# A change to a kernel

A Trainium2 kernel in Tile. Each change is traced through the code before it is run; then its result is given, and at the end why.

## The inputs

From the reference program:

~~~python
D_MODEL = 2048
BATCH = 1
SEQ = 1024
DEPTH = 1
GRID_W = 64
CTX_LEN = 256
N_MIXERS = 2
N_HEADS = 16
HEAD_DIM = D_MODEL // N_HEADS
NA_MAX_ROWS = 8
NA_COLS = 16
CONV_WIDTH = 3
N_EXPERTS = 16
EC_FACTOR = 2
D_FF_EXPERT = D_MODEL // 2
N_MOD = 6
RMS_EPS = 1e-6
NEG_INF = -1e30
N_CONV_LAYERS = (DEPTH + N_MIXERS - 1) // N_MIXERS
N_NA_LAYERS = DEPTH // N_MIXERS
kernel_name = "hybrid_shortconv_natten_ecmoe_dit"
_drawn_inputs = setup_inputs
def setup_inputs(seed: int = 0) -> dict:
    key = jax.random.key(seed)
    ks = jax.random.split(key, 20)
    D, F, E = D_MODEL, D_FF_EXPERT, N_EXPERTS
    nrm = jax.random.normal
    return {
        'x': nrm(ks[0], (BATCH, SEQ, D), jnp.float32),
        'c': nrm(ks[1], (BATCH, D), jnp.float32),
        'ctx': nrm(ks[2], (BATCH, CTX_LEN, D), jnp.float32),
        'c_ctx': nrm(ks[3], (D,), jnp.float32),
        'w_ada': nrm(ks[4], (DEPTH, D, N_MOD * D), jnp.float32) * (0.5 * D ** -0.5),
        'b_ada': nrm(ks[5], (DEPTH, N_MOD * D), jnp.float32) * 0.01,
        'norm_g': 1.0 + 0.02 * nrm(ks[6], (DEPTH, 2, D), jnp.float32),
        'conv_w_in': nrm(ks[7], (N_CONV_LAYERS, D, 3 * D), jnp.float32) * D ** -0.5,
        'conv_w': nrm(ks[8], (N_CONV_LAYERS, CONV_WIDTH, D), jnp.float32) * CONV_WIDTH ** -0.5,
        'conv_w_out': nrm(ks[9], (N_CONV_LAYERS, D, D), jnp.float32) * D ** -0.5,
        'attn_w_qkv': nrm(ks[10], (N_NA_LAYERS, D, 3 * D), jnp.float32) * D ** -0.5,
        'attn_w_out': nrm(ks[11], (N_NA_LAYERS, D, D), jnp.float32) * D ** -0.5,
        'attn_rpb': 0.1 * nrm(ks[12], (N_NA_LAYERS, N_HEADS, 2 * NA_MAX_ROWS - 1, 2 * NA_COLS - 1), jnp.float32),
        'w_router': nrm(ks[13], (DEPTH, D, E), jnp.float32) * D ** -0.5,
        'w1': nrm(ks[14], (DEPTH, E, D, F), jnp.float32) * D ** -0.5,
        'w3': nrm(ks[15], (DEPTH, E, D, F), jnp.float32) * D ** -0.5,
        'w2': nrm(ks[16], (DEPTH, E, F, D), jnp.float32) * F ** -0.5,
        'final_g': 1.0 + 0.02 * nrm(ks[17], (D,), jnp.float32),
    }
def setup_inputs(seed=0):
    import zlib
    import numpy as np
    out = dict(_drawn_inputs(seed))
    spreads = {}
    factors = {'b_ada': 3.645, 'norm_g': 3.933, 'final_g': 2.823}
    for name, (base, spread) in spreads.items():
        noise = np.random.default_rng([zlib.crc32(name.encode()), seed]).standard_normal(out[name].shape)
        drawn = base * np.exp(spread * noise) if base else spread * noise
        out[name] = __import__('jax').numpy.asarray(drawn.astype(out[name].dtype))
    for name, factor in factors.items():
        out[name] = (out[name] * factor).astype(out[name].dtype)
    return out
~~~

## The kernel

This version passes the check below. Parts that the changes do not touch are left out, as marked.

~~~python
from contextlib import ExitStack
import concourse.bass as bass
import concourse.tile as tile
from concourse import mybir
from concourse._compat import with_exitstack
F32 = mybir.dt.float32
F32R = mybir.dt.float32r
BF16 = mybir.dt.bfloat16
I32 = mybir.dt.int32
AF = mybir.ActivationFunctionType
OP = mybir.AluOpType
AX = mybir.AxisListType
P = 128
N = 1024
D = 2048
E = 16
F = 1024
CAP = 128
NC_ = N // P
KD = D // P
KF = F // P
EPS = 1e-6
NSLOT = 41
def dram(t, offset, *dims):
    return bass.AP(tensor=t.tensor, offset=t.offset + offset, ap=[list(d) for d in dims])
@with_exitstack
def hybrid_layer(ctx: ExitStack, tc: tile.TileContext, x, c, w_ada, b_ada, norm_g, w_in, w_conv, w_out,
                 w_router, w1, w3, w2, final_g, out):
# ... lines 29 to 31 left out
    consts = ctx.enter_context(tc.tile_pool(name="consts", bufs=1))
    slots = ctx.enter_context(tc.tile_pool(name="slots", bufs=NSLOT))
    scratch = ctx.enter_context(tc.tile_pool(name="scratch", bufs=1, space=bass.MemoryType.DRAM))
    psum = ctx.enter_context(tc.tile_pool(name="psum", bufs=2, space=bass.MemoryType.PSUM))
    ctx.enter_context(tc.manual_schedule())
    def slot(dtype=F32, name="s"):
        return slots.tile([P, 1024], dtype, name=name, tag="s")
    def acc_bank():
        return psum.tile([P, 512], F32, name="acc", tag="acc", bufs=6)
    def tr_bank():
        return psum.tile([P, 512], F32, name="tr", tag="tr", bufs=2)
    mm = nc.tensor.matmul
    def v3(t, b=128):
        return t.rearrange("p (a b) -> p a b", b=b)
    def split(raw, hi=None, lo=None):
        hi = slot(F32R, "hi") if hi is None else hi
        lo = slot(F32R, "lo") if lo is None else lo
        nc.scalar.copy(hi, raw)
        nc.vector.tensor_sub(lo, raw, hi.bitcast(F32))
        return hi, lo
    def rsqrt(y, v, t):
        nc.scalar.activation(y, v, AF.Sqrt)
        nc.vector.reciprocal(y, y)
        nc.vector.tensor_mul(t, y, y)
        nc.vector.tensor_mul(t, t, v)
        nc.vector.tensor_scalar(t, t, -0.5, 1.5, op0=OP.mult, op1=OP.add)
        nc.vector.tensor_mul(y, y, t)
    ident = consts.tile([P, P], F32, name="ident")
    iot = consts.tile([P, P], F32, name="iot")
    nc.gpsimd.iota(iot, pattern=[[1, P]], base=0, channel_multiplier=-1, allow_small_or_imprecise_dtypes=True)
    nc.vector.tensor_scalar(ident, iot, 0.0, None, op0=OP.is_equal)
    before = consts.tile([P, P], BF16, name="before")
    nc.vector.tensor_scalar(before, iot, 0.0, None, op0=OP.is_gt)
    ones_b = consts.tile([P, P], BF16, name="ones_b")
    nc.vector.memset(ones_b, 1.0)
    ones = consts.tile([P, 1], F32, name="ones")
    nc.vector.memset(ones, 1.0)
    slot_ids = iot
# ... lines 70 to 92 stand in the diff
    S1 = consts.tile([P, KD], F32, name="S1")
    G2 = consts.tile([P, KD], F32, name="G2")
    S2 = consts.tile([P, KD], F32, name="S2")
    def w4(name):
        return wp.tile([P, 1024], F32, name=name, tag="w4", bufs=6)
    ada1_acc, ada1_raw = {}, {}
    def load_ada1(i):
# ... lines 100 to 110 stand in the diff
            nc.sync.dma_start(v3(t, 256), dram(w_ada, q * 4 * P * 6 * D + m * D + g * 256,
                                               [6 * D, P], [P * 6 * D, 4], [1, 256]))
            ada1_raw[i].append(t)
    def load_win(h):
        n, half = divmod(h, 2)
        j, part = divmod(n, 3)
        col = (2, 1, 0)[part] * D + j * P
        t = slot(name="wraw")
        nc.sync.dma_start(v3(t), dram(w_in, half * 8 * P * 3 * D + col, [3 * D, P], [P * 3 * D, 8], [1, P]))
        return t
# ... lines 121 to 135 stand in the diff
        whl[h] = split(raws.pop(h))
    def conv_in_mm(banks, h, k8, first, last):
        whi, wlo = whl[h]
        k = (h % 2) * 8 + k8
        ws, wl = whi[:, k8 * P:(k8 + 1) * P], wlo[:, k8 * P:(k8 + 1) * P]
        for i, (w, hh) in enumerate(((ws, hhi[k]), (ws, hlo[k]), (wl, hhi[k]))):
# ... lines 142 to 200 stand in the diff
    ada_raw, ada_acc = {}, {}
    def ada_load(i):
        if i >= len(ada_loads):
            return
        u, kk = ada_loads[i]
        m, q = ada_units[u]
        col = m * D + q * 512
        if kk == 0:
            a = wp.tile([P, 512], F32, name="ada_acc")
            nc.gpsimd.memset(a, 0.0)
            nc.gpsimd.dma_start(a[0:1], dram(b_ada, col, [512, 1], [1, 512]))
            ada_acc[u] = a
        t = w4("ada_raw").rearrange("p (a b) -> p a b", b=512)
        nc.sync.dma_start(t, dram(w_ada, kk * 2 * P * 6 * D + col, [6 * D, P], [P * 6 * D, 2], [1, 512]))
        ada_raw[i] = t
    def ada_use(i):
        if i < 0 or i >= len(ada_loads):
            return
        u, kk = ada_loads[i]
        m, q = ada_units[u]
        t, a = ada_raw.pop(i), ada_acc[u]
        for r in range(2):
            k = 2 * kk + r
            nc.vector.scalar_tensor_tensor(a, t[:, r], silu_c[:, k:k + 1], a, op0=OP.mult, op1=OP.add)
        if kk < 7:
            return
        ps = tr_bank()
        if m in (2, 5):
            mm(ps[0:1], ones, a, start=True, stop=True)
            row = a[0:1]
            nc.scalar.copy(row, ps[0:1])
            nc.gpsimd.dma_start(mods[(m == 5):(m == 5) + 1, q * 512:(q + 1) * 512], row)
        else:
            for i in range(4):
                mm(ps[:, i:i + 1], a[:, i * P:(i + 1) * P], ones, start=True, stop=True)
            s = slice(4 * q, 4 * q + 4)
            if m == 3:
                nc.vector.tensor_copy(S2[:, s], ps[:, :4])
            else:
                nc.vector.scalar_tensor_tensor(G2[:, s], ps[:, :4], 1.0, ng2[:, s], op0=OP.add, op1=OP.mult)
    zd = scratch.tile([KD, P, N], F32, name="zd")
    conv = {}
    def evac(n):
        j, part = divmod(n, 3)
        bk = banks.pop(n)
        if part == 0:
            u = w4("u")
            for b in range(2):
                nc.scalar.copy(u[:, b * 512:(b + 1) * 512], bk[b])
            conv[j] = u
        elif part == 1:
            u = conv[j]
            for b in range(2):
                s = slice(b * 512, (b + 1) * 512)
                nc.vector.tensor_mul(u[:, s], bk[b], u[:, s])
            t = w4("cv")
            nc.vector.tensor_scalar(t, u, wc(1, j), None, op0=OP.mult)
            nc.vector.scalar_tensor_tensor(t[:, 1:], u[:, :N - 1], wc(0, j), t[:, 1:], op0=OP.mult, op1=OP.add)
            nc.vector.scalar_tensor_tensor(t[:, :N - 1], u[:, 1:], wc(2, j), t[:, :N - 1], op0=OP.mult, op1=OP.add)
# ... lines 260 to 269 left out
        raws[h] = load_win(h)
# ... lines 271 to 279 left out
    def wo_load():
# ... lines 281 to 283 left out
        pt, q, kp = wo_seq[i]
# ... lines 285 to 288 left out
    def wo_split():
# ... lines 290 to 292 left out
        wo[wo_seq[i]] = split(wraw.pop(i))
        wo_n[1] += 1
    def z_load(pt, kp):
        t = slot(name="zraw")
        nc.sync.dma_start(v3(t, 512),
                          zd[2 * kp:2 * kp + 2, :, pt * 512:(pt + 1) * 512].rearrange("k p t -> p k t"))
        zraw[pt, kp] = t
    def z_split(pt, kp):
        zhl[pt, kp] = split(zraw.pop((pt, kp)))
    def x_load(pt, q):
        xq_t[pt, q] = []
        for i in range(2):
            t = slot(name="xq")
            nc.sync.dma_start(v3(t, 512), dram(x, (pt * 4 + 2 * i) * P * D + q * 512, [D, P], [P * D, 2], [1, 512]))
            xq_t[pt, q].append(t)
    pre = []
    for kp in range(7):
        pre.append((lambda kp=kp: z_load(0, kp)))
        if kp:
            pre.append((lambda kp=kp: z_split(0, kp - 1)))
        if kp in (1, 2, 3, 4):
            pre.append(wo_load)
        if kp in (4, 5):
            pre.append(wo_split)
    pre.append(lambda: z_split(0, 6))
    pre.append(lambda: x_load(0, 0))
# ... lines 319 to 322 left out
    for h in range(6, NH):
        n, half = divmod(h, 2)
        if h + LA < NH:
            raws[h + LA] = load_win(h + LA)
        for _ in range(2):
# ... lines 328 to 330 left out
        if h + 2 < NH:
            win_split(h + 2)
        if half == 0:
            banks[n] = [acc_bank(), acc_bank()]
        for k8 in range(8):
            conv_in_mm(banks[n], h, k8, half == 0 and k8 == 0, half == 1 and k8 == 7)
            if h >= LAST:
                for _ in range(2):
                    if pre:
                        pre.pop(0)()
        whl.pop(h)
        if half:
            evac(n)
    while pre:
        pre.pop(0)()
    z_load(0, 7)
    work.close()
# ... lines 348 to 354 stand in the diff
    for k in range(KD):
        mm(ps[:, :E], S2[:, k:k + 1].to_broadcast([P, P]), wr[:, k], start=k == 0, stop=k == KD - 1)
    rbias = consts.tile([P, E], F32, name="rbias")
    nc.vector.tensor_copy(rbias, ps[:, :E])
    g1b = big.tile([P, D], F32, name="g1b", bufs=1)
    nc.gpsimd.dma_start(g1b, mods[0:1].to_broadcast([P, D]))
    x1d = scratch.tile([N, D], F32, name="x1d")
    accd = scratch.tile([N, D], F32, name="accd")
    def out_mm(bank, ch, q, k):
        pt, i = divmod(ch, 4)
        zh, zl = zhl[pt, k // 2]
        wh, wl = wo[pt, q, k // 2]
        zs = slice((k % 2) * 512 + i * P, (k % 2) * 512 + (i + 1) * P)
        ws = slice((k % 2) * 512, (k % 2 + 1) * 512)
        mm(bank, zh[:, zs], wh[:, ws], start=k == 0, stop=False)
        mm(bank, zh[:, zs], wl[:, ws], start=False, stop=False)
        mm(bank, zl[:, zs], wh[:, ws], start=False, stop=k == KD - 1)
    ss2 = consts.tile([P, NC_, 4], F32, name="ss2")
    r2 = consts.tile([P, NC_], F32, name="r2")
    aff = consts.tile([P, NC_, E], F32, name="aff")
    lg = consts.tile([P, E], F32, name="lg")
    sm = consts.tile([P, 4], F32, name="sm")
    lbank = {}
    def xblock(ch, q):
        pt, i = divmod(ch, 4)
        return xq_t[pt, q][i // 2][:, (i % 2) * 512:(i % 2 + 1) * 512]
    def out_evac(bank, ch, q):
        t = big.tile([P, 512], F32, name="tmp")
        nc.vector.tensor_mul(t, bank, g1b[:, q * 512:(q + 1) * 512])
        xq = xblock(ch, q)
        nc.vector.tensor_add(xq, t, xq)
        nc.scalar.activation(t, xq, AF.Square, accum_out=ss2[:, ch, q:q + 1])
    def x1_store(pt, q):
        for i in range(2):
            for dst in (x1d, accd):
                r0 = (pt * 4 + 2 * i) * P
                nc.gpsimd.dma_start(dst[r0:r0 + 2 * P, q * 512:(q + 1) * 512].rearrange("(c p) d -> p c d", p=P),
                                    v3(xq_t[pt, q][i], 512))
# ... lines 393 to 412 stand in the diff
        nc.vector.tensor_reduce(sm[:, 0:1], ss2[:, ch], axis=AX.X, op=OP.add)
        nc.vector.tensor_scalar(sm[:, 0:1], sm[:, 0:1], 1.0 / D, EPS, op0=OP.mult, op1=OP.add)
        rsqrt(r, sm[:, 0:1], sm[:, 1:2])
        nc.vector.scalar_tensor_tensor(lg, lbank[pt][:, i0 * E:(i0 + 1) * E], r, rbias, op0=OP.mult, op1=OP.add)
        nc.vector.tensor_reduce(sm[:, 2:3], lg, axis=AX.X, op=OP.max)
        nc.vector.tensor_scalar(lg, lg, sm[:, 2:3], None, op0=OP.subtract)
        nc.scalar.activation(lg, lg, AF.Exp, accum_out=sm[:, 3:4])
        nc.vector.reciprocal(sm[:, 3:4], sm[:, 3:4])
        nc.vector.tensor_scalar(aff[:, ch], lg, sm[:, 3:4], None, op0=OP.mult)
    def wo_ready(key):
        while key not in wo:
            wo_load()
            wo_split()
    todo = []
    pt1 = []
    for pt in range(2):
        for q in range(4):
            if q < 3:
                x_load(pt, q + 1)
            elif pt == 0:
                x_load(1, 0)
            if pt == 1 and q == 3:
                break
            bk = [acc_bank() for _ in range(4)]
            for k in range(KD):
                if k % 2 == 0:
                    if pt == 0 and q == 0 and k == 14:
                        z_split(0, 7)
                    wo_ready((pt, q, k // 2))
                    wo_load()
# ... lines 443 to 450 stand in the diff
                        zhl.pop((0, k // 2))
                        z_load(1, k // 2)
                        if k > 1:
                            z_split(1, k // 2 - 1)
            if pt == 0 and q == 3:
                z_split(1, 7)
            if pt == 1 and q == 0:
                for i in range(4):
                    softmax(i)
            for i in range(4):
                out_evac(bk[i], 4 * pt + i, q)
# ... lines 462 to 474 stand in the diff
    def c_load():
# ... lines 476 to 482 stand in the diff
        nload[0] += 1
    def c_split():
# ... lines 485 to 491 stand in the diff
        if c0 == 0:
            rows_e[e] = slot(name="arow")
        for b in range(c0 // 4, (c1 + 3) // 4):
            lo, hi = max(c0, 4 * b), min(c1, 4 * b + 4)
            ps = tr_bank()
            for ch in range(lo, hi):
                nc.tensor.transpose(ps[:, (ch - 4 * b) * P:(ch - 4 * b + 1) * P],
                                    aff[:, ch, e:e + 1].to_broadcast([P, P]), ident)
            nc.scalar.copy(rows_e[e][:, lo * P:hi * P], ps[:, (lo - 4 * b) * P:(hi - 4 * b) * P])
    def rank_part(e, src, t0, t1):
        if e not in rank_ps:
            rank_ps[e] = acc_bank()
            rank_n[e] = 0
        ps, row = rank_ps[e], rows_e[e]
        a = aff[:, src, e:e + 1]
        g = mp.tile([P, N + P], BF16, name="cmp")
        m = min(max(src + 1, t0), t1)
        if m > t0:
            nc.vector.tensor_scalar(g[:, t0 * P:m * P], row[:, t0 * P:m * P], a, None, op0=OP.is_lt)
        if t1 > m:
            nc.vector.tensor_scalar(g[:, m * P:t1 * P], row[:, m * P:t1 * P], a, None, op0=OP.is_le)
        own = t0 <= src < t1
        if own:
            nc.vector.scalar_tensor_tensor(g[:, N:], row[:, src * P:(src + 1) * P], a, before,
                                           op0=OP.is_equal, op1=OP.mult)
        todo_mm = [(t, g[:, t * P:(t + 1) * P]) for t in range(t0, t1)]
        if own:
            todo_mm.append((src, g[:, N:]))
        def count():
            for t, w in todo_mm:
                mm(ps[:, t:t + 1], w, ones_b[:, :1], start=rank_n[e] == 0, stop=True, skip_group_check=True)
                rank_n[e] += 1
        rank_todo.append(count)
    rank_todo = []
    def rank_flush():
        while rank_todo:
            rank_todo.pop(0)()
    K = 20
    for i in range(4):
        ch = 4 + i
        bank = acc_bank()
        for k in range(KD):
            if i == 0 and k % 2 == 0:
                wo_ready((1, 3, k // 2))
# ... lines 536 to 544 stand in the diff
            if i == 3 and k >= 6:
                rank_flush()
                if k - 6 < 7:
                    rank_part(0, k - 6, 0, 7)
            if i == 3 and k % 2 == 1:
                wo.pop((1, 3, k // 2))
                zhl.pop((1, k // 2))
                for _ in range(3):
                    if nload[0] < K:
                        c_load()
# ... lines 555 to 561 stand in the diff
    aux = consts.tile([P, NC_, E, 3], F32, name="aux")
    tok = consts.tile([P, NC_], F32, name="tok")
    nc.gpsimd.iota(tok, pattern=[[P, NC_]], base=0, channel_multiplier=1, allow_small_or_imprecise_dtypes=True)
# ... lines 565 to 575 stand in the diff
        for k in range(NC_):
            mm(ps[:, :3], oh[:, k * P:(k + 1) * P], aux[:, k, e], start=k == 0, stop=k == NC_ - 1)
        inf = mp.tile([P, 4], F32, name="inf")
        nc.vector.tensor_copy(inf[:, :3], ps[:, :3])
        idx = mp.tile([P, 1], I32, name="idx")
        nc.vector.tensor_copy(idx, inf[:, 0:1])
        info[e] = (inf, idx)
    def rowsbuf():
        return fin.tile([P, D], F32, name="rowsbuf", bufs=2)
    def gather(e):
        idx = info[e][1]
        g = rowsbuf()
        nc.gpsimd.indirect_dma_start(out=g, out_offset=None, in_=x1d[:, :],
                                     in_offset=bass.IndirectOffsetOnAxis(ap=idx[:, :1], axis=0))
        xg[e] = g
# ... lines 591 to 614 stand in the diff
    for c_ in range(7):
        rank_part(0, c_, 7, 8)
        rank_flush()
    select(0)
    p2.close()
    fin = ctx.enter_context(tc.tile_pool(name="fin", bufs=1))
    g2b = fin.tile([P, D], F32, name="g2b")
# ... lines 622 to 704 stand in the diff
    import numpy as np
    import concourse.bacc as bacc
    from concourse.bass_utils import run_bass_kernel_spmd
    nc = bacc.Bacc("TRN2", target_bir_lowering=False, num_devices=1)
    arrays, args = {}, []
    for name in _INS:
        a = np.ascontiguousarray(inputs[name])
        arrays[name] = a
        args.append(nc.dram_tensor(name, a.shape, mybir.dt.from_np(a.dtype), kind="ExternalInput").ap())
    o = nc.dram_tensor("out", (1, N, D), F32, kind="ExternalOutput").ap()
    with tile.TileContext(nc) as tc:
        hybrid_layer(tc, *args, o)
    r = run_bass_kernel_spmd(nc, [arrays], core_ids=[0])
    return r.results[0]["out"]
~~~

## The check

Each version is built for the chip and then run in the instruction-level simulator with its race detector on. The run must end, and the outputs must be finite and agree with the reference within bounds. A version can fail by a data race, a semaphore race, a deadlock, NaN or inf, wrong values, a read of memory that it has not written, or a refusal by the build. The simulator fills memory that was never written with NaN and refuses most reads of bytes that still belong to an earlier tile. Tile gives a tile its slot at its first write; tiles of one tag take their slots in the order in which the code first writes them, while other ready work may be reordered; a deadlock over slots is found when the kernel is built.

## Change 1, to the kernel above

~~~diff
--- before.py
+++ after.py
@@ -70,23 +70,28 @@
     nc.gpsimd.iota(slot_ids, pattern=[[1, P]], base=0, channel_multiplier=0, allow_small_or_imprecise_dtypes=True)
     work = ctx.enter_context(ExitStack())
     wp = work.enter_context(tc.tile_pool(name="work", bufs=2))
-    rows = slot(name="rows")[:96, :P]
+    rows = slot(name="rows")[:, :P]
     nc.scalar.dma_start(rows[0:16], dram(c, 0, [P, 16], [1, P]))
     nc.scalar.dma_start(rows[16:48], dram(norm_g, 0, [P, 32], [1, P]))
     nc.scalar.dma_start(rows[48:96], dram(w_conv, 0, [P, 48], [1, P]))
+    nc.scalar.dma_start(rows[96:128], dram(b_ada, 0, [P, 32], [1, P]))
     xcol = []
     for j in range(KD):
         t = slot(name="xcol")
         nc.sync.dma_start(v3(t), dram(x, j * P, [D, P], [P * D, NC_], [1, P]))
         xcol.append(t)
     wr = consts.tile([P, KD, E], F32, name="wr")
+    nc.scalar.dma_start(wr, dram(w_router, 0, [E, P], [P * E, KD], [1, E]))
     ps = tr_bank()
-    nc.tensor.transpose(ps[:, :96], rows, ident[:96, :96])
-    cols = consts.tile([P, 96], F32, name="cols")
-    nc.vector.tensor_copy(cols, ps[:, :96])
+    nc.tensor.transpose(ps[:, :P], rows, ident)
+    cols = consts.tile([P, P], F32, name="cols")
+    nc.vector.tensor_copy(cols, ps[:, :P])
     silu_c = consts.tile([P, KD], F32, name="silu_c")
     nc.scalar.activation(silu_c, cols[:, 0:16], AF.Silu)
     ng1, ng2 = cols[:, 16:32], cols[:, 32:48]
+    ba1 = cols[:, 96:112]
+    nc.vector.tensor_scalar(cols[:, 112:128], cols[:, 112:128], 1.0, None, op0=OP.add)
+    ba2 = cols[:, 112:128]
     def wc(i, j):
         return cols[:, 48 + 16 * i + j:49 + 16 * i + j]
     G1 = consts.tile([P, KD], F32, name="G1")
@@ -100,11 +105,6 @@
         if i >= 32:
             return
         g, q = divmod(i, 4)
-        if q == 0:
-            acc = wp.tile([P, 2, 256], F32, name="ada_acc")
-            nc.gpsimd.memset(acc, 0.0)
-            nc.gpsimd.dma_start(acc[0:1], dram(b_ada, g * 256, [2 * D, 1], [D, 2], [1, 256]))
-            ada1_acc[g] = acc
         ada1_raw[i] = []
         for m in range(2):
             t = w4("wa")
@@ -121,15 +121,35 @@
     for i in range(3):
         load_ada1(i)
     ss = consts.tile([P, KD, NC_], F32, name="ss")
+    xT_t = []
     for j in range(KD):
+        t = slot(name="xT")
+        for b in range(2):
+            ps = tr_bank()
+            for i in range(4):
+                nc.tensor.transpose(ps[:, i * P:(i + 1) * P], xcol[j][:, (4 * b + i) * P:(4 * b + i + 1) * P], ident)
+            nc.scalar.copy(t[:, b * 512:(b + 1) * 512], ps)
+        xT_t.append(t)
         sq = slot(name="sq")
-        nc.scalar.activation(sq, xcol[j], AF.Square)
+        if j % 3 == 2:
+            nc.scalar.activation(sq, xcol[j], AF.Square)
+        else:
+            nc.gpsimd.tensor_tensor(sq, xcol[j], xcol[j], op=OP.mult)
         nc.vector.tensor_reduce(ss[:, j], v3(sq), axis=AX.X, op=OP.add)
-    st = consts.tile([P, 4, NC_], F32, name="st")
-    rstd = consts.tile([P, NC_], F32, name="rstd")
+        xcol[j] = None
+    st = consts.tile([P, 3, NC_], F32, name="st")
     nc.vector.tensor_reduce(st[:, 0], ss.rearrange("p j c -> p c j"), axis=AX.X, op=OP.add)
     nc.vector.tensor_scalar(st[:, 1], st[:, 0], 1.0 / D, EPS, op0=OP.mult, op1=OP.add)
-    rsqrt(rstd, st[:, 1], st[:, 2])
+    rsqrt(st[:, 0], st[:, 1], st[:, 2])
+    rrow = slot(name="rrow")
+    for b in range(2):
+        ps = tr_bank()
+        for i in range(4):
+            nc.tensor.transpose(ps[:, i * P:(i + 1) * P],
+                                st[:, 0, 4 * b + i:4 * b + i + 1].to_broadcast([P, P]), ident)
+        nc.scalar.copy(rrow[:, b * 512:(b + 1) * 512], ps)
+    for j in range(KD):
+        nc.gpsimd.tensor_tensor(xT_t[j], xT_t[j], rrow, op=OP.mult)
     raws, whl = {}, {}
     hhi, hlo = [None] * KD, [None] * KD
     def win_split(h):
@@ -142,59 +162,79 @@
             for b in range(2):
                 mm(banks[b], w, hh[:, b * 512:(b + 1) * 512], start=first and i == 0, stop=last and i == 2)
     banks = {n: [acc_bank(), acc_bank()] for n in range(3)}
-    hw = {}
-    def conv_group(g):
-        half = g // 4
+    def conv_k(k):
         for n in range(3):
-            for k8 in (2 * (g % 4), 2 * (g % 4) + 1):
-                conv_in_mm(banks[n], 2 * n + half, k8, g == 0 and k8 == 0, g == 7 and k8 == 7)
+            conv_in_mm(banks[n], 2 * n + k // 8, k % 8, k == 0, k == KD - 1)
+    def ada1_dve(i):
+        g, q = divmod(i, 4)
+        acc = ada1_acc[g]
+        for kk in range(3):
+            k = 4 * q + kk
+            for m in range(2):
+                w = v3(ada1_raw[i][m], 256)[:, kk]
+                if k == 0:
+                    nc.vector.tensor_scalar(acc[:, m], w, silu_c[:, k:k + 1], None, op0=OP.mult)
+                else:
+                    nc.vector.scalar_tensor_tensor(acc[:, m], w, silu_c[:, k:k + 1], acc[:, m],
+                                                   op0=OP.mult, op1=OP.add)
+    ada1_ps = {}
+    def ada1_pe(i):
+        g, q = divmod(i, 4)
+        if q == 0:
+            ada1_ps[g] = tr_bank()
+        ps = ada1_ps[g]
+        k = 4 * q + 3
+        for m in range(2):
+            w = v3(ada1_raw[i][m], 256)[:, 3]
+            for b in range(2):
+                mm(ps[:, 2 * m + b:2 * m + b + 1], w[:, b * P:(b + 1) * P], silu_c[:, k:k + 1],
+                   start=q == 0 and m == 0 and b == 0, stop=False, skip_group_check=True)
+    def hT(j):
+        th = slot(name="hT")
+        hi, lo = slot(F32R, "hi"), slot(F32R, "lo")
+        nc.scalar.activation(hi, xT_t[j], AF.Identity, bias=S1[:, j:j + 1], scale=G1[:, j:j + 1])
+        nc.scalar.activation(th, xT_t[j], AF.Identity, bias=S1[:, j:j + 1], scale=G1[:, j:j + 1])
+        xT_t[j] = None
+        hhi[j], hlo[j] = hi, lo
+        return lambda: nc.vector.tensor_sub(lo, th, hi.bitcast(F32))
+    for n in range(3):
+        raws[2 * n] = load_win(2 * n)
+    lo_todo = []
     for g in range(8):
-        if g == 0:
-            for n in range(3):
-                raws[2 * n] = load_win(2 * n)
-        acc = ada1_acc.pop(g)
+        ada1_acc[g] = wp.tile([P, 2, 256], F32, name="ada_acc")
         for q in range(4):
-            ts = ada1_raw.pop(4 * g + q)
-            for kk in range(4):
-                k = 4 * q + kk
-                for m in range(2):
-                    nc.vector.scalar_tensor_tensor(acc[:, m], v3(ts[m], 256)[:, kk], silu_c[:, k:k + 1], acc[:, m],
-                                                   op0=OP.mult, op1=OP.add)
-            load_ada1(4 * g + q + 3)
-        ps = tr_bank()
+            i = 4 * g + q
+            ada1_dve(i)
+            ada1_pe(i)
+            load_ada1(i + 3)
+            if lo_todo and q < 2:
+                lo_todo.pop(0)()
+            if g == 1 and q == 0:
+                for n in range(3):
+                    win_split(2 * n)
+            if g == 5 and q == 0:
+                for n in range(3):
+                    win_split(2 * n + 1)
+            if g and q in (1, 2):
+                conv_k(2 * (g - 1) + q - 1)
+                if 2 * (g - 1) + q - 1 == 7:
+                    for n in range(3):
+                        whl.pop(2 * n)
+                        raws[2 * n + 1] = load_win(2 * n + 1)
+        acc, ps = ada1_acc.pop(g), ada1_ps.pop(g)
         for m in range(2):
-            for i in range(2):
-                mm(ps[:, 2 * m + i:2 * m + i + 1], acc[:, m, i * P:(i + 1) * P], ones, start=True, stop=True)
+            for b in range(2):
+                mm(ps[:, 2 * m + b:2 * m + b + 1], acc[:, m, b * P:(b + 1) * P], ones, start=False, stop=True,
+                   skip_group_check=True)
         d2 = slice(2 * g, 2 * g + 2)
-        nc.vector.scalar_tensor_tensor(G1[:, d2], ps[:, 2:4], 1.0, ng1[:, d2], op0=OP.add, op1=OP.mult)
-        nc.vector.tensor_copy(S1[:, d2], ps[:, 0:2])
-        for j in (2 * g, 2 * g + 1):
-            xs = slot(name="xs")
-            nc.gpsimd.tensor_tensor(v3(xs), v3(xcol[j]), rstd[:, :, None].to_broadcast([P, NC_, P]), op=OP.mult)
-            t = xs
-            for b in range(2):
-                ps = tr_bank()
-                for i in range(4):
-                    nc.tensor.transpose(ps[:, i * P:(i + 1) * P], xs[:, (4 * b + i) * P:(4 * b + i + 1) * P], ident)
-                hw[b] = ps
-            th = slot(name="hT")
-            for b in range(2):
-                nc.scalar.activation(th[:, b * 512:(b + 1) * 512], hw[b], AF.Identity,
-                                     bias=S1[:, j:j + 1], scale=G1[:, j:j + 1])
-            hhi[j], hlo[j] = split(th)
-        if g == 0:
-            for n in range(3):
-                win_split(2 * n)
-        if g:
-            conv_group(g - 1)
-        if g == 3:
-            for n in range(3):
-                raws[2 * n + 1] = load_win(2 * n + 1)
-        if g == 4:
-            for n in range(3):
-                whl.pop(2 * n)
-                win_split(2 * n + 1)
-    conv_group(7)
+        nc.vector.tensor_add(S1[:, d2], ps[:, 0:2], ba1[:, d2])
+        nc.vector.tensor_add(G1[:, d2], ps[:, 2:4], ba2[:, d2])
+        nc.vector.tensor_mul(G1[:, d2], G1[:, d2], ng1[:, d2])
+        lo_todo += [hT(2 * g), hT(2 * g + 1)]
+    for f in lo_todo:
+        f()
+    conv_k(14)
+    conv_k(15)
     mods = scratch.tile([2, D], F32, name="mods")
     ada_units = [(m, q) for m in (2, 3, 4, 5) for q in range(4)]
     ada_loads = [(u, kk) for u in range(len(ada_units)) for kk in range(8)]
@@ -348,7 +388,6 @@
     mp = ctx.enter_context(tc.tile_pool(name="moe", bufs=2))
     p2 = ctx.enter_context(ExitStack())
     big = p2.enter_context(tc.tile_pool(name="big", bufs=2))
-    nc.scalar.dma_start(wr, dram(w_router, 0, [E, P], [P * E, KD], [1, E]))
     wrp = consts.tile([P, KD, E], F32, name="wrp")
     nc.vector.tensor_tensor(wrp, wr, G2[:, :, None].to_broadcast([P, KD, E]), op=OP.mult)
     ps = tr_bank()
@@ -393,20 +432,29 @@
     def x1_store_one(ch, q):
         for dst in (x1d, accd):
             nc.gpsimd.dma_start(dst[ch * P:(ch + 1) * P, q * 512:(q + 1) * 512], xblock(ch, q))
-    def out_router(ch, q):
-        pt, i0 = divmod(ch, 4)
+    def out_transpose(ch, q):
         xq = xblock(ch, q)
         ps = tr_bank()
         for i in range(4):
             nc.tensor.transpose(ps[:, i * P:(i + 1) * P], xq[:, i * P:(i + 1) * P], ident)
         xT = big.tile([P, 512], F32, name="x1T")
         nc.scalar.copy(xT, ps)
+        return xT
+    def out_logits(ch, q, xT):
+        pt, i0 = divmod(ch, 4)
         if pt not in lbank:
             lbank[pt] = acc_bank()
         for i in range(4):
             k = 4 * q + i
             mm(lbank[pt][:, i0 * E:(i0 + 1) * E], xT[:, i * P:(i + 1) * P], wrp[:, k],
                start=ch % 4 == 0 and k == 0, stop=k == KD - 1, skip_group_check=True)
+    log_todo = []
+    def router_step():
+        if log_todo:
+            out_logits(*log_todo.pop(0))
+        if todo:
+            t = todo.pop(0)
+            log_todo.append((*t, out_transpose(*t)))
     def softmax(ch):
         pt, i0 = divmod(ch, 4)
         r = r2[:, ch:ch + 1]
@@ -443,8 +491,8 @@
                     wo_split()
                 for i in range(4):
                     out_mm(bk[i], 4 * pt + i, q, k)
-                if todo and k % 3 == 2:
-                    out_router(*todo.pop(0))
+                if k % 3 == 2:
+                    router_step()
                 if k % 2 == 1:
                     wo.pop((pt, q, k // 2))
                     if pt == 0 and q == 3:
@@ -462,13 +510,22 @@
                 todo.append((4 * pt + i, q))
             x1_store(pt, q)
     chunks = []
-    for e in range(E):
+    def up_chunks(e):
         for k in range(KD):
-            chunks.append((w1, e * D * F + k * P * F, F))
-            chunks.append((w3, e * D * F + k * P * F, F))
+            chunks.append((w1, e * D * F + k * P * F, F, k in NAT))
+            chunks.append((w3, e * D * F + k * P * F, F, k in NAT))
+    def down_chunks(e):
         for hf in range(2):
             for k in range(KF):
-                chunks.append((w2, e * F * D + k * P * D + hf * 1024, D))
+                chunks.append((w2, e * F * D + k * P * D + hf * 1024, D, False))
+    NAT = (1, 3, 5, 7)
+    up_chunks(0)
+    for e in range(1, E):
+        up_chunks(e)
+        down_chunks(e - 1)
+    down_chunks(E - 1)
+    def is_nat(i):
+        return chunks[i][3]
     craw, chl = {}, {}
     nload = [0]
     nsplit = [0]
@@ -476,7 +533,7 @@
         i = nload[0]
         if i >= len(chunks):
             return
-        src, off, stride = chunks[i]
+        src, off, stride, _ = chunks[i]
         t = slot(name="craw")
         nc.sync.dma_start(t, dram(src, off, [stride, P], [1, 1024]))
         craw[i] = t
@@ -485,7 +542,8 @@
         i = nsplit[0]
         if i >= len(chunks):
             return
-        chl[i] = split(craw.pop(i))
+        if not is_nat(i):
+            chl[i] = split(craw.pop(i))
         nsplit[0] += 1
     rows_e, rank_ps, rank_n = {}, {}, {}
     def rank_rows(e, c0, c1):
@@ -536,9 +594,9 @@
                 wo_load()
                 wo_split()
             out_mm(bank, ch, 3, k)
-            if todo and k % 3 == 2:
-                out_router(*todo.pop(0))
-                if i and not todo:
+            if k in (2, 3, 5, 8, 11) if i == 0 else k in (2, 4):
+                router_step()
+                if i and k == 4:
                     softmax(ch - 1)
             if i == 3 and k == 5:
                 rank_rows(0, 0, 7)
@@ -555,7 +613,8 @@
         out_evac(bank, ch, 3)
         x1_store_one(ch, 3)
         todo.append((ch, 3))
-    out_router(*todo.pop(0))
+    router_step()
+    router_step()
     softmax(7)
     while nload[0] < K:
         c_load()
@@ -565,11 +624,12 @@
     nc.gpsimd.tensor_copy(aux[:, :, :, 0], tok[:, :, None].to_broadcast([P, NC_, E]))
     nc.gpsimd.tensor_copy(aux[:, :, :, 1], aff)
     nc.gpsimd.tensor_copy(aux[:, :, :, 2], r2[:, :, None].to_broadcast([P, NC_, E]))
-    info, xg, xT = {}, {}, {}
+    info, xg, oh_t = {}, {}, {}
     def select(e):
         pos = mp.tile([P, NC_], F32, name="pos")
         nc.vector.tensor_copy(pos, rank_ps.pop(e)[:, :NC_])
         oh = slot(name="oh")
+        oh_t[e] = oh
         nc.vector.tensor_tensor(v3(oh), slot_ids[:, None, :].to_broadcast([P, NC_, P]),
                                 pos[:, :, None].to_broadcast([P, NC_, P]), op=OP.is_equal)
         ps = tr_bank()
@@ -591,24 +651,95 @@
     def gathered(e):
         g = xg[e]
         nc.vector.tensor_scalar(g, g, info[e][0][:, 2:3], None, op0=OP.mult)
-    def xe_half(e, hf):
+    xe = {}
+    def xe_part(e, b):
+        if b == 0:
+            xe[e] = [[slot(name="xe"), slot(F32R, "hi"), slot(F32R, "lo")] for _ in range(2)]
+        t, hi, lo = xe[e][b // 2]
         g = xg[e]
-        t = slot(name="xe")
-        for b in range(2):
-            ps = tr_bank()
-            for i in range(4):
-                k = 8 * hf + 4 * b + i
-                nc.tensor.transpose(ps[:, i * P:(i + 1) * P], g[:, k * P:(k + 1) * P], ident)
-            for i in range(4):
-                k = 8 * hf + 4 * b + i
-                nc.scalar.activation(t[:, (4 * b + i) * P:(4 * b + i + 1) * P], ps[:, i * P:(i + 1) * P],
-                                     AF.Identity, bias=S2[:, k:k + 1], scale=G2[:, k:k + 1])
-        xT.setdefault(e, []).append(split(t))
-    def use_chunk(i, banks, sh, sl, first, last):
+        ps = tr_bank()
+        for i in range(4):
+            k = 4 * b + i
+            nc.tensor.transpose(ps[:, i * P:(i + 1) * P], g[:, k * P:(k + 1) * P], ident)
+        for i in range(4):
+            k = 4 * b + i
+            s = slice((k % 8) * P, (k % 8 + 1) * P)
+            nc.scalar.activation(t[:, s], ps[:, i * P:(i + 1) * P], AF.Identity, bias=S2[:, k:k + 1],
+                                 scale=G2[:, k:k + 1])
+        s = slice((b % 2) * 512, (b % 2 + 1) * 512)
+        split(t[:, s], hi[:, s], lo[:, s])
+    def use_chunk(i, banks, sf, sh, sl, first, last):
+        if is_nat(i):
+            w = craw.pop(i)
+            for b in range(2):
+                mm(banks[b], sf, w[:, b * 512:(b + 1) * 512], start=first, stop=last)
+            return
         wh, wl = chl.pop(i)
         for w, a, f, l in ((wh, sh, first, False), (wl, sh, False, False), (wh, sl, False, last)):
             for b in range(2):
                 mm(banks[b], a, w[:, b * 512:(b + 1) * 512], start=f, stop=l)
+    hmid, hT2 = {}, {}
+    def gate_up(e, ab, ub):
+        hm = slot(name="hm")
+        for b in range(2):
+            s = slice(b * 512, (b + 1) * 512)
+            nc.scalar.activation(hm[:, s], ab[b], AF.Silu)
+            nc.vector.tensor_mul(hm[:, s], ub[b], hm[:, s])
+        hmid[e] = hm
+    def hid_part(e, b):
+        if b == 0:
+            hT2[e] = (slot(F32R, "hh"), slot(F32R, "hl"))
+        hh, hl = hT2[e]
+        hm = hmid[e]
+        ps = tr_bank()
+        for i in range(4):
+            nc.tensor.transpose(ps[:, i * P:(i + 1) * P], hm[:, (4 * b + i) * P:(4 * b + i + 1) * P], ident)
+        s = slice(b * 512, (b + 1) * 512)
+        nc.scalar.copy(hh[:, s], ps)
+        nc.vector.tensor_sub(hl[:, s], ps, hh[:, s].bitcast(F32))
+    step = [0]
+    SL = 3
+    def next_chunk():
+        i = step[0]
+        step[0] += 1
+        while nsplit[0] <= min(i + SL, len(chunks) - 1):
+            c_split()
+        if nload[0] - i < K:
+            c_load()
+        return i
+    def seg_up(e, hooks):
+        ab = [acc_bank() for _ in range(2)]
+        ub = [acc_bank() for _ in range(2)]
+        for k in range(KD):
+            t, xh, xl = xe[e][k // 8]
+            s = slice((k % 8) * P, (k % 8 + 1) * P)
+            for bk in (ab, ub):
+                use_chunk(next_chunk(), bk, t[:, s], xh[:, s], xl[:, s], k == 0, k == KD - 1)
+            for f in hooks.get(k, ()):
+                f()
+        xe.pop(e)
+        gate_up(e, ab, ub)
+    def seg_down(e, hooks, emit):
+        hh, hl = hT2[e]
+        for hf in range(2):
+            yb = [acc_bank() for _ in range(2)]
+            for k in range(KF):
+                s = slice(k * P, (k + 1) * P)
+                use_chunk(next_chunk(), yb, None, hh[:, s], hl[:, s], k == 0, k == KF - 1)
+                for f in hooks.get(8 * hf + k, ()):
+                    f()
+            emit(hf, yb)
+        hT2.pop(e)
+    def y_evac(e, y, hf, yb):
+        for b in range(2):
+            s = slice(hf * 1024 + b * 512, hf * 1024 + (b + 1) * 512)
+            nc.vector.scalar_tensor_tensor(y[:, s], yb[b], info[e][0][:, 1:2], g2b[:, s], op0=OP.mult, op1=OP.mult)
+    def down_scatter(e, hooks):
+        y = rowsbuf()
+        seg_down(e, hooks, lambda hf, yb: y_evac(e, y, hf, yb))
+        nc.gpsimd.indirect_dma_start(out=accd[:, :],
+                                     out_offset=bass.IndirectOffsetOnAxis(ap=info[e][1][:, :1], axis=0),
+                                     in_=y, in_offset=None, compute_op=OP.add)
     rank_rows(0, 7, 8)
     rank_part(0, 7, 0, 8)
     rank_flush()
@@ -622,83 +753,91 @@
     gather(0)
     nc.gpsimd.dma_start(g2b, mods[1:2].to_broadcast([P, D]))
     gathered(0)
+    for b in range(4):
+        xe_part(0, b)
+    def up_hooks(e):
+        h = {k: [] for k in range(KD)}
+        if e < E:
+            h[0].append(lambda: rank_rows(e, 0, NC_))
+            for k in range(NC_ + 1):
+                h[k].append(rank_flush)
+                if k < NC_:
+                    h[k].append(lambda k=k: rank_part(e, k, 0, NC_))
+            h[9] += [lambda: select(e), lambda: gather(e)]
+            h[14].append(lambda: gathered(e))
+        return h
+    h = up_hooks(1)
+    seg_up(0, h)
+    for b in range(4):
+        xe_part(1, b)
+    h = up_hooks(2)
+    h[2].append(lambda: hid_part(0, 0))
+    h[3].append(lambda: hid_part(0, 1))
+    seg_up(1, h)
+    for e in range(E - 2):
+        h = {k: [] for k in range(16)}
+        h[3].append(lambda: hid_part(e + 1, 0))
+        h[4].append(lambda: hid_part(e + 1, 1))
+        for b in range(4):
+            h[7 + 2 * b].append(lambda b=b: xe_part(e + 2, b))
+        down_scatter(e, h)
+        seg_up(e + 2, up_hooks(e + 3))
+    L = E - 1
+    oht = slot(F32R, "oht")
+    h = {k: [] for k in range(16)}
+    h[3].append(lambda: hid_part(L, 0))
+    h[4].append(lambda: hid_part(L, 1))
+    def oht_part(b):
+        ps = tr_bank()
+        for i in range(4):
+            nc.tensor.transpose(ps[:, i * P:(i + 1) * P], oh_t[L][:, (4 * b + i) * P:(4 * b + i + 1) * P], ident)
+        nc.scalar.copy(oht[:, b * 512:(b + 1) * 512], ps)
+    h[6].append(lambda: oht_part(0))
+    h[7].append(lambda: oht_part(1))
+    down_scatter(L - 1, h)
+    fg = [slot(name="fg") for _ in range(2)]
     for hf in range(2):
-        xe_half(0, hf)
-    c_split()
-    c_split()
-    step = [0]
-    def next_chunk():
-        c_load()
-        c_split()
-        i = step[0]
-        step[0] += 1
-        return i
-    for e in range(E):
-        ab = [acc_bank() for _ in range(2)]
-        ub = [acc_bank() for _ in range(2)]
-        for k in range(KD):
-            xh, xl = xT[e][k // 8]
-            s = slice((k % 8) * P, (k % 8 + 1) * P)
-            for bk in (ab, ub):
-                use_chunk(next_chunk(), bk, xh[:, s], xl[:, s], k == 0, k == KD - 1)
-            if e + 1 < E:
-                if k == 0:
-                    rank_rows(e + 1, 0, NC_)
-                rank_flush()
-                if k < NC_:
-                    rank_part(e + 1, k, 0, NC_)
-                if k == 8:
-                    select(e + 1)
-                    gather(e + 1)
-                if k == 14:
-                    gathered(e + 1)
-        xT.pop(e)
-        hm = slot(name="hm")
+        nc.scalar.dma_start(fg[hf], dram(final_g, hf * 1024, [0, P], [1, 1024]))
+    res = {}
+    def res_load(ch):
+        res[ch] = [slot(name="fin") for _ in range(2)]
+        for hf in range(2):
+            nc.sync.dma_start(res[ch][hf], accd[ch * P:(ch + 1) * P, hf * 1024:(hf + 1) * 1024])
+    sf = consts.tile([P, NC_, 8], F32, name="sf")
+    y = rowsbuf()
+    yhl = {}
+    def combine(ch, hf):
+        yh, yl = yhl[hf]
+        o = oht[:, ch * P:(ch + 1) * P]
+        bk = [acc_bank() for _ in range(2)]
         for b in range(2):
             s = slice(b * 512, (b + 1) * 512)
-            nc.scalar.activation(hm[:, s], ab[b], AF.Silu)
-            nc.vector.tensor_mul(hm[:, s], ub[b], hm[:, s])
-        if e + 1 < E:
-            for hf in range(2):
-                xe_half(e + 1, hf)
-        hh, hl = slot(F32R, "hh"), slot(F32R, "hl")
+            mm(bk[b], o, yh[:, s], start=True, stop=False)
+            mm(bk[b], o, yl[:, s], start=False, stop=True)
+        t = res[ch][hf]
         for b in range(2):
-            ps = tr_bank()
-            for i in range(4):
-                nc.tensor.transpose(ps[:, i * P:(i + 1) * P], hm[:, (4 * b + i) * P:(4 * b + i + 1) * P], ident)
             s = slice(b * 512, (b + 1) * 512)
-            nc.scalar.copy(hh[:, s], ps)
-            nc.vector.tensor_sub(hl[:, s], ps, hh[:, s].bitcast(F32))
-        y = rowsbuf()
-        inf, idx = info.pop(e)
-        for hf in range(2):
-            yb = [acc_bank() for _ in range(2)]
-            for k in range(KF):
-                s = slice(k * P, (k + 1) * P)
-                use_chunk(next_chunk(), yb, hh[:, s], hl[:, s], k == 0, k == KF - 1)
-            for b in range(2):
-                s = slice(hf * 1024 + b * 512, hf * 1024 + (b + 1) * 512)
-                nc.vector.scalar_tensor_tensor(y[:, s], yb[b], inf[:, 1:2], g2b[:, s], op0=OP.mult, op1=OP.mult)
-        nc.gpsimd.indirect_dma_start(out=accd[:, :], out_offset=bass.IndirectOffsetOnAxis(ap=idx[:, :1], axis=0),
-                                     in_=y, in_offset=None, compute_op=OP.add)
-    fg = [slot(name="fg") for _ in range(2)]
-    for hf in range(2):
-        nc.sync.dma_start(fg[hf], dram(final_g, hf * 1024, [0, P], [1, 1024]))
-    sf = consts.tile([P, 4 * NC_], F32, name="sf")
+            nc.vector.tensor_add(t[:, s], bk[b], t[:, s])
+        sq = slot(name="sq")
+        nc.scalar.activation(sq, t, AF.Square, accum_out=sf[:, ch, hf:hf + 1])
+    def last_emit(hf, yb):
+        y_evac(L, y, hf, yb)
+        yhl[hf] = split(y[:, hf * 1024:(hf + 1) * 1024])
+    h = {k: [] for k in range(16)}
     for ch in range(NC_):
-        t = [slot(name="fin") for _ in range(2)]
-        f = sf[:, 4 * ch:4 * ch + 4]
-        for hf in range(2):
-            nc.sync.dma_start(t[hf], accd[ch * P:(ch + 1) * P, hf * 1024:(hf + 1) * 1024])
-        sq = slot(name="sq")
-        for hf in range(2):
-            nc.scalar.activation(sq, t[hf], AF.Square, accum_out=f[:, hf:hf + 1])
+        h[ch].append(lambda ch=ch: res_load(ch))
+        h[8 + ch].append(lambda ch=ch: combine(ch, 0))
+    seg_down(L, h, last_emit)
+    for ch in range(NC_):
+        combine(ch, 1)
+        f = sf[:, ch]
         nc.vector.tensor_add(f[:, 2:3], f[:, 0:1], f[:, 1:2])
         nc.vector.tensor_scalar(f[:, 2:3], f[:, 2:3], 1.0 / D, EPS, op0=OP.mult, op1=OP.add)
-        rsqrt(f[:, 3:4], f[:, 2:3], f[:, 0:1])
+        rsqrt(f[:, 3:4], f[:, 2:3], f[:, 4:5])
         for hf in range(2):
-            nc.vector.scalar_tensor_tensor(t[hf], t[hf], f[:, 3:4], fg[hf], op0=OP.mult, op1=OP.mult)
-            nc.scalar.dma_start(out[ch * P:(ch + 1) * P, hf * 1024:(hf + 1) * 1024], t[hf])
+            t = res[ch][hf]
+            nc.vector.scalar_tensor_tensor(t, t, f[:, 3:4], fg[hf], op0=OP.mult, op1=OP.mult)
+            nc.sync.dma_start(out[ch * P:(ch + 1) * P, hf * 1024:(hf + 1) * 1024], t)
 _INS = ["x", "c", "w_ada", "b_ada", "norm_g", "conv_w_in", "conv_w", "conv_w_out", "w_router", "w1", "w3", "w2",
         "final_g"]
 def kernel(**inputs):
~~~

### Trace

1. Hunks in order.
   - `rows`/`cols` widen to 128, `b_ada` enters rows 96:128, and the `wr` load moves up.
   - The bias preload of `ada_acc` goes.
   - `xT` transposes, squares partly on GpSimd, `rrow`.
   - The first-conv loop: `ada1_dve`, `ada1_pe`, `hT`, `conv_k`; tags `s`, `tr`, `acc`, `ada_acc`.
   - The later `wr` load is removed.
   - `out_router` splits into `out_transpose`/`out_logits`.
   - Chunks are reordered, with unsplit `NAT` chunks.
   - `oh_t` keeps one-hots; `xe_part`, `hid_part`, `seg_up`, `seg_down`, `down_scatter` replace the expert loop. Tags `s`, `acc`, `tr`, `rowsbuf`, and the per-expert `inf`/`idx`.
   - The last expert is combined by matmul.

2. Modulation columns. `rows[96:128]` holds b_ada 0..4095, so columns 96:112 are shift and 112:128 scale, the latter raised by 1. `G1 = (ps + ba2) * ng1` equals the old form. All 128 rows are written before the transpose.

3. Does the partial sum on TensorE survive sharing one bank? At q=0, m=0, b=0 `start` is true; columns 1, 2 and 3 follow with `start=False`. The Trainium skill's PSUM page states that the first clears the bits of the bank and that a write onto a clear bit overwrites. For q=1..3 it adds, then `acc` against `ones` adds the kk=0..2 part. No other `tr_bank()` is taken within g. `acc` is fully written at k=0 by `tensor_scalar`. Closed.

4. `rrow`: transposing a broadcast `st[:, 0, c]` gives r[token] along the free axis, matching `xT` as [feature, token]. GpSimd operands here are SBUF only, legal.

5. Are `lo` halves written before `conv_k` reads them? In group g, q=0 pops the sub for j=2(g-1) and q=1 the one for 2(g-1)+1; `conv_k` runs at q=1 and q=2 on those. At g=1 that is j=0 and 1; at g=4, q=2 it is k=7, whereupon the even weights go and the odd ones load; they are split at g=5, q=0, ahead of k=8. The final loop covers j=14, 15. Each read follows its write.

6. Slots of tag `s` at the fullest point, g=7: 28 hi/lo, 6 weight halves, 2 xT = 36. The first `hT` adds th, hi and lo (39), releases an xT (38), and the second reaches 41. Even counting `lo` early, the count equals NSLOT = 41 and does not exceed it.

7. Router. Five steps per block at k=2,5,8,11,14: four transposes, logits one step later, all finished at k=14, before `softmax(i)`. In the tail, i=0 has steps at 2,3,5,8,11; for i≥1 transpose at 2, logits at 4, then `softmax(ch-1)`. `rank_rows(0, 0, 7)` at i=3, k=5 follows softmax(6). Two final steps serve channel 7.

8. Chunk order is up0, up1, down0, up2, down1, ..., up15, down14, down15; consumption is `seg_up(0)`, `seg_up(1)`, then down(e), up(e+2) for e=0..13, then 14 and 15. They match. NAT indices 1,3,5,7 never carry `first` (k=0) or `last` (k=15).

9. The expert loop is now one segment deeper: down(e) comes after up(e+1), and up(e+1) selects e+2. Which per-expert buffers live across that? `rowsbuf` has 2: g0 is finished by `xe_part(0)`, g1 before seg_up(1), g2 with y0, so at most two. Accumulation banks: four in `seg_up` plus one rank bank, within 6. Tag `s`: about 24 for chunks, 6 `xe`, 4 hidden halves, a row and a one-hot, below 41.

10. Now the pair in `select`: `inf = mp.tile([P, 4], F32, name="inf")` and `idx = mp.tile([P, 1], I32, name="idx")`, in `mp = ...tile_pool(name="moe", bufs=2)`. Neither passes its own `bufs`, so each tag has two slots. Count them by trip.
   - `select(0)` runs before `fin` opens: inf0, slot one.
   - `seg_up(0, up_hooks(1))` at k=9: `select(1)` writes inf1, slot two.
   - `seg_up(1, up_hooks(2))` at k=9: `select(2)` writes inf2, needing a third slot or the release of inf0.

11. When is inf0 last read? `y_evac` reads `info[e][0][:, 1:2]`, and the scatter reads `info[e][1]`. For e=0 both sit in `down_scatter(0, h)`, called in the `for e in range(E - 2)` loop, after `seg_up(1, h)`. The old loop did down(e) and its scatter before the next body called `select(e + 2)`, so two sufficed: `inf, idx = info.pop(e)` came first.

12. Could the reader be reordered ahead of the third write? `y_evac(0)` needs `yb` from down chunks of expert 0, which on TensorE follow all of `seg_up(1)`. On VectorE it follows the copy into inf2, and `ctx.enter_context(tc.manual_schedule())` keeps the written order. Moreover down(0)'s matmuls stand behind up(1), whose k=9 hook contains expert 2's selection. So inf2's `tensor_copy` waits for inf0's release, that release waits for `y_evac(0)`, and `y_evac(0)` stands behind the copy on the same engine. `idx` has the same cycle: idx2 waits for the scatter of expert 0. No printed line raises the count.

13. The last-expert code, briefly: `oht` is [slot, token], so `combine` places rows correctly; `res_load` reads `accd` after scatter 14. With 16 result slots, tag `s` stays near 36. Nothing earlier than the cycle appears there.

14. Forecast: the early rewrite holds up. The deeper expert pipeline needs three live `inf` and `idx` tiles with two slots, on every schedule, so the slot wait closes on itself and should be reported when the kernel is built, before any value is computed.

Verdict before the run: it deadlocks (chance of passing: 4 in 100).

### Result

The version deadlocked.

~~~text
DeadlockException: Deadlock detected!
Tile inf_11014 (needed by I-11015, InstTensorCopy from kernel.py::639) is waiting for a slot of tag 'inf' (without tag= or offset=, a tile's tag is its name) of pool 'moe' (bufs=2); all of that tag's slots are held by inf_10095, inf_10480.
If the tiles on a line above must be live at the same time, raise bufs= for their tag or give some of them another tag.
  line 854, in kernel: with tile.TileContext(nc) as tc:
~~~

## Trying a fix

Steps 10 to 12 found this: inf_10095 and inf_10480 are inf0 and inf1, and inf_11014 is inf2, waiting in pool 'moe' (bufs=2). Three slots cover the deeper pipeline. Tag idx, unnamed by the message, has the same shortage and gets the same count.

~~~diff
--- before.py
+++ after.py
@@ -636,7 +636,7 @@
         for k in range(NC_):
             mm(ps[:, :3], oh[:, k * P:(k + 1) * P], aux[:, k, e], start=k == 0, stop=k == NC_ - 1)
-        inf = mp.tile([P, 4], F32, name="inf")
+        inf = mp.tile([P, 4], F32, name="inf", bufs=3)
         nc.vector.tensor_copy(inf[:, :3], ps[:, :3])
-        idx = mp.tile([P, 1], I32, name="idx")
+        idx = mp.tile([P, 1], I32, name="idx", bufs=3)
         nc.vector.tensor_copy(idx, inf[:, 0:1])
         info[e] = (inf, idx)
~~~

With three slots, inf2 and idx2 start beside experts 0 and 1. Expert 3 is selected in seg_up(3 - 1), after down_scatter(0), so a fourth is never needed. The two extra tiles add a few dozen padded bytes per partition. The remaining risk is a fault in the later expert loop or the last combine, which the deadlock hid; the counts of tags s, rowsbuf and acc there fit, so a pass is likely. Chance of passing: 84 in 100.

The patched version passed the check.

The pass shows that no other fault which the check can see stood behind the slot wait; the patched version was not run on a chip. The patch cures the fault for the check: it raises two counts, adds no ordering and keeps the whole change, and gives up only a little SBUF. Neither of the two changed lines was tested alone, so the need for the `idx` line rests on the code. No other place needs mending.

## Why change 1 failed

In the order that is kept, a tag needs as many slots as the most of its tiles that are between their first write and their last read or write at one time; by the check's slot rule a further first write waits for a release, and under `tc.manual_schedule()` a release that stands behind that write cannot come. Before the change, each expert was evacuated and scattered before the selection two experts on, so two slots were enough.

On a chip. The build stops while the instructions are being ordered, so no program exists and nothing reaches a chip.

The trace in hindsight. The forecast of a deadlock was right, and for the right cause. Steps 10 to 12 decided it, and they hold.

Step 14's "on every schedule" has a ground that step 12 does not give. `y_evac(0)` first writes a `rowsbuf` tile that comes after the one `gather(2)` writes, and `gather(2)` reads the `idx` of expert 2, which is copied from its `inf`. The check's rule on first writes of one tag therefore puts `y_evac(0)` behind that selection even without `tc.manual_schedule()`.

The patched version leaves the first-conv loop, the router steps and the last-expert combine as the change wrote them, so the doubts closed in steps 2 to 8 and 13 ended in no failure. Step 12's `idx` cycle was not run alone: the message names only `inf`, and the patch raised both tags together. Step 9's figure for tag `s` is an estimate, not an exact count.

To carry over. When a change moves a consumer later in the order that is kept, count, for the tag of every tile it reads, the most tiles that are written and not yet read or written for the last time, and compare that with the `bufs` of that tag.
